# RMS-normalised block with stick-breaking attention and gated linear attention

A Trainium2 kernel in Tile, and a series of changes to it. Each change is traced through the code, then its result is given.

The kernel streams weight units of w_in and w_out through nc.sync, splits each into an F32R high part and a remainder, and sums three matmul terms per tile into four PSUM accumulators per product. Side work such as the input norm, the gate decays, both attentions and the transposes is written as Python generators, which product resumes through side.step() on a simulated clock side.t. PE keeps the order in which the code emits its matmuls, while the other engines are reordered by priority under tracked data dependencies. Tiles of a tag share a fixed number of slots, and the counter held bounds the ring tiles taken through rt. The final loop adds the residual x to the four output products and stores the sum.

## The reference

~~~python
import jax, jax.numpy as jnp
from jax import lax
import numpy as np
D_MODEL = 2048
BATCH = 1
SEQ = 512
DEPTH = 1
CHUNK = 64
QUERY_BLOCK = 128
D_MIX = D_MODEL
SB_WIDTH = D_MIX // 2
SB_HEADS = 8
SB_HEAD_DIM = SB_WIDTH // SB_HEADS
GLA_VALUE_WIDTH = D_MIX - SB_WIDTH
GLA_HEADS = 4
GLA_KEY_WIDTH = GLA_VALUE_WIDTH // 2
GLA_HEAD_K = GLA_KEY_WIDTH // GLA_HEADS
GLA_HEAD_V = GLA_VALUE_WIDTH // GLA_HEADS
GLA_GATE_RANK = 16
GLA_GATE_TAU = 16.0
NORM_EPS = 1e-6
SPLIT_SIZES = (SB_WIDTH, SB_WIDTH, SB_WIDTH, SB_WIDTH,
               GLA_KEY_WIDTH, GLA_KEY_WIDTH, GLA_VALUE_WIDTH,
               GLA_VALUE_WIDTH, GLA_GATE_RANK)
IN_WIDTH = sum(SPLIT_SIZES)
kernel_name = "hybrid_stickbreaking_gla_block"
def rms_norm(x, gain):
    xf = x.astype(jnp.float32)
    y = xf * lax.rsqrt(jnp.mean(xf * xf, axis=-1, keepdims=True) + NORM_EPS)
    return (y * gain.astype(jnp.float32)).astype(x.dtype)
def to_heads(t, n_heads):
    b, s, w = t.shape
    return t.reshape(b, s, n_heads, w // n_heads).transpose(0, 2, 1, 3)
def from_heads(t):
    b, h, s, d = t.shape
    return t.transpose(0, 2, 1, 3).reshape(b, s, h * d)
def stick_breaking_attention(q, k, v):
    _, _, s_len, d = q.shape
    scale = d ** -0.5
    outs = []
    for i in range(s_len // QUERY_BLOCK):
        start = i * QUERY_BLOCK
        end = start + QUERY_BLOCK
        qb = q[:, :, start:end].astype(jnp.float32)
        kb = k[:, :, :end].astype(jnp.float32)
        vb = v[:, :, :end].astype(jnp.float32)
        z = jnp.einsum('bhqd,bhkd->bhqk', qb, kb) * scale
        t_idx = start + jnp.arange(QUERY_BLOCK)[:, None]
        s_idx = jnp.arange(end)[None, :]
        mask = s_idx < t_idx
        log_fail = jnp.where(mask, jax.nn.log_sigmoid(-z), 0.0)
        later = lax.cumsum(log_fail, axis=3, reverse=True) - log_fail
        w = jnp.where(mask, jnp.exp(jax.nn.log_sigmoid(z) + later), 0.0)
        outs.append(jnp.einsum('bhqk,bhkd->bhqd', w, vb))
    return jnp.concatenate(outs, axis=2).astype(v.dtype)
def gated_linear_attention(q, k, v, log_alpha):
    b, h, s_len, dk = q.shape
    dv = v.shape[-1]
    n_c = s_len // CHUNK
    qf = (q.astype(jnp.float32) * dk ** -0.5).reshape(b, h, n_c, CHUNK, dk)
    kf = k.astype(jnp.float32).reshape(b, h, n_c, CHUNK, dk)
    vf = v.astype(jnp.float32).reshape(b, h, n_c, CHUNK, dv)
    cum = jnp.cumsum(log_alpha.astype(jnp.float32).reshape(b, h, n_c, CHUNK, dk), axis=3)
    q_dec = qf * jnp.exp(cum)
    k_inv = kf * jnp.exp(-cum)
    scores = jnp.einsum('bhncd,bhned->bhnce', q_dec, k_inv)
    causal = jnp.arange(CHUNK)[None, :] <= jnp.arange(CHUNK)[:, None]
    scores = jnp.where(causal, scores, 0.0)
    o_intra = jnp.einsum('bhnce,bhnev->bhncv', scores, vf)
    cum_last = cum[:, :, :, -1:, :]
    kv = jnp.einsum('bhncd,bhncv->bhndv', kf * jnp.exp(cum_last - cum), vf)
    chunk_decay = jnp.exp(cum_last[:, :, :, 0, :])
    def step(state, inp):
        dec, kv_c = inp
        return dec[..., None] * state + kv_c, state
    init = jnp.zeros((b, h, dk, dv), jnp.float32)
    _, states = lax.scan(step, init, (jnp.moveaxis(chunk_decay, 2, 0), jnp.moveaxis(kv, 2, 0)))
    states = jnp.moveaxis(states, 0, 2)
    o_inter = jnp.einsum('bhncd,bhndv->bhncv', q_dec, states)
    return (o_intra + o_inter).reshape(b, h, s_len, dv).astype(v.dtype)
def setup_inputs(seed: int = 0) -> dict:
    key = jax.random.key(seed)
    ks = jax.random.split(key, 11)
    f32 = jnp.float32
    x = jax.random.normal(ks[0], (BATCH, SEQ, D_MODEL), f32)
    norm_gain = 1.0 + 0.02 * jax.random.normal(ks[1], (DEPTH, D_MODEL), f32)
    w_in = jax.random.normal(ks[2], (DEPTH, D_MODEL, IN_WIDTH), f32) * D_MODEL ** -0.5
    sb_q_gain = 1.0 + 0.02 * jax.random.normal(ks[3], (DEPTH, SB_HEAD_DIM), f32)
    sb_k_gain = 1.0 + 0.02 * jax.random.normal(ks[4], (DEPTH, SB_HEAD_DIM), f32)
    sb_o_gain = 1.0 + 0.02 * jax.random.normal(ks[5], (DEPTH, SB_WIDTH), f32)
    gla_w_alpha = jax.random.normal(ks[6], (DEPTH, GLA_GATE_RANK, GLA_KEY_WIDTH), f32) * GLA_GATE_RANK ** -0.5
    gla_b_alpha = 0.1 * jax.random.normal(ks[7], (DEPTH, GLA_KEY_WIDTH), f32)
    gla_o_gain = 1.0 + 0.02 * jax.random.normal(ks[8], (DEPTH, GLA_VALUE_WIDTH), f32)
    w_out = jax.random.normal(ks[9], (DEPTH, D_MIX, D_MODEL), f32) * (0.5 * D_MIX ** -0.5)
    return {"x": x, "norm_gain": norm_gain, "w_in": w_in, "sb_q_gain": sb_q_gain,
            "sb_k_gain": sb_k_gain, "sb_o_gain": sb_o_gain, "gla_w_alpha": gla_w_alpha,
            "gla_b_alpha": gla_b_alpha, "gla_o_gain": gla_o_gain, "w_out": w_out}
def reference(x, norm_gain, w_in, sb_q_gain, sb_k_gain, sb_o_gain, gla_w_alpha,
              gla_b_alpha, gla_o_gain, w_out):
    offsets = np.cumsum(SPLIT_SIZES)[:-1].tolist()
    for layer in range(DEPTH):
        h = rms_norm(x, norm_gain[layer])
        proj = jnp.einsum('bsd,de->bse', h, w_in[layer])
        (sb_q, sb_k, sb_v, sb_g, gl_q, gl_k, gl_v, gl_g, gl_lr) = jnp.split(proj, offsets, axis=-1)
        q = rms_norm(to_heads(sb_q, SB_HEADS), sb_q_gain[layer])
        k = rms_norm(to_heads(sb_k, SB_HEADS), sb_k_gain[layer])
        v = to_heads(sb_v, SB_HEADS)
        a_out = stick_breaking_attention(q, k, v)
        a_out = rms_norm(a_out, sb_o_gain[layer].reshape(SB_HEADS, 1, SB_HEAD_DIM))
        a_out = from_heads(a_out) * jax.nn.silu(sb_g)
        gate_logits = jnp.einsum('bsr,rk->bsk', gl_lr, gla_w_alpha[layer]) + gla_b_alpha[layer]
        log_alpha = jax.nn.log_sigmoid(gate_logits.astype(jnp.float32)) / GLA_GATE_TAU
        b_out = gated_linear_attention(to_heads(gl_q, GLA_HEADS), to_heads(gl_k, GLA_HEADS),
                                       to_heads(gl_v, GLA_HEADS), to_heads(log_alpha, GLA_HEADS))
        b_out = rms_norm(b_out, gla_o_gain[layer].reshape(GLA_HEADS, 1, GLA_HEAD_V))
        b_out = from_heads(b_out) * jax.nn.silu(gl_g)
        mixed = jnp.concatenate([a_out, b_out], axis=-1)
        x = x + jnp.einsum('bse,ed->bsd', mixed, w_out[layer]).astype(x.dtype)
    return x
_drawn_inputs = setup_inputs
def setup_inputs(seed=0):
    import zlib
    import numpy as np
    out = dict(_drawn_inputs(seed))
    spreads = {}
    factors = {'norm_gain': 5.157,
     'sb_q_gain': 8.0,
     'sb_k_gain': 8.0,
     'sb_o_gain': 8.0,
     'gla_b_alpha': 6.373,
     'gla_o_gain': 8.0}
    for name, (base, spread) in spreads.items():
        noise = np.random.default_rng([zlib.crc32(name.encode()), seed]).standard_normal(out[name].shape)
        drawn = base * np.exp(spread * noise) if base else spread * noise
        out[name] = __import__('jax').numpy.asarray(drawn.astype(out[name].dtype))
    for name, factor in factors.items():
        out[name] = (out[name] * factor).astype(out[name].dtype)
    return out
~~~

## The kernel

This version passes the check below.

~~~python
from contextlib import ExitStack
import concourse.bass as bass
import concourse.tile as tile
from concourse import mybir
from concourse._compat import with_exitstack
F32 = mybir.dt.float32
F32R = mybir.dt.float32r
AF = mybir.ActivationFunctionType
ALU = mybir.AluOpType
PSUM = bass.MemoryType.PSUM
P = 128
S = 512
D = 2048
NK = D // P
NB = S // P
KU = 2
NU = NK // KU
NG_IN = 14
NG_OUT = 4
SBH = 8
GH = 4
RANK = 16
EPS = 1e-6
INV_TAU = 1.0 / 16.0
HD_SCALE = float(P) ** -0.5
V_NG, V_GQ, V_GK, V_GO, V_BA, V_GGO, NV = 0, 16, 17, 18, 26, 30, 38
NWK, NWT, NRING = 8, 6, 26
URGENT = 1500
LAT_W = 12.0
class Sides:
    def __init__(self):
        self.t = 0.0
        self.chains = []
    def spawn(self, gen):
        c = [gen, None, self.t]
        self.chains.append(c)
        self.advance(c)
    def advance(self, c):
        try:
            y = next(c[0])
        except StopIteration:
            self.chains.remove(c)
            return
        c[1], c[2] = (y, self.t) if callable(y) else (None, self.t + y)
    def step(self):
        for c in self.chains:
            if c[2] <= self.t and (c[1] is None or c[1]()):
                self.advance(c)
                return
    def until(self, cond):
        while not cond():
            t = self.t
            self.step()
            if self.t == t:
                self.t += 0.5
    def idle(self):
        return not self.chains
@with_exitstack
def body(ctx: ExitStack, tc: tile.TileContext, x, xT, w_in, w_lr, w_alpha, vecs, w_out, out):
    nc = tc.nc
    const = ctx.enter_context(tc.tile_pool(name="const", bufs=1))
    hpool = ctx.enter_context(tc.tile_pool(name="hpool", bufs=1))
    wpool = ctx.enter_context(tc.tile_pool(name="wpool", bufs=1))
    work = ctx.enter_context(tc.tile_pool(name="work", bufs=1))
    small = ctx.enter_context(tc.tile_pool(name="small", bufs=1))
    ring = ctx.enter_context(tc.tile_pool(name="ring", bufs=1))
    pacc = ctx.enter_context(tc.tile_pool(name="pacc", bufs=4, space=PSUM))
    pside = ctx.enter_context(tc.tile_pool(name="pside", bufs=4, space=PSUM))
    ctx.enter_context(tc.manual_schedule(engines={mybir.EngineType.PE}))
    side = Sides()
    def mm(o, l, r, **kw):
        n = r.free_size()
        slow = 4.0 if l.dtype == F32 or n < 256 else 1.0
        side.t += n * slow * 0.422e-3
        nc.tensor.matmul(o, l, r, **kw)
    def transpose(o, i):
        side.t += 0.109
        nc.tensor.transpose(o, i, ident)
    def ptile(name):
        return pside.tile([P, S], F32, name=name, tag="side")
    def wk(name, dt=F32):
        return work.tile([P, S], dt, name=name, tag="wk", bufs=NWK)
    held = [0]
    def rt(name, dt=F32):
        held[0] += 1
        assert held[0] <= NRING, name
        return ring.tile([P, S], dt, name=name, tag="ring", bufs=NRING)
    def drop(n):
        held[0] -= n
    def room(n):
        return lambda: held[0] + n <= NRING
    def spl(name):
        return work.tile([P, S], F32R, name=name, tag="spl", bufs=8)
    def sm(name, n):
        return small.tile([P, n], F32, name=name, tag=f"sm{n}", bufs=16)
    def urgent():
        return tc.high_priority(offset=URGENT)
    turn = [0]
    def evac(dst, src, scale=None):
        turn[0] ^= 1
        if turn[0]:
            if scale is None:
                nc.scalar.copy(dst, src)
            else:
                nc.scalar.activation(dst, src, AF.Copy, scale=scale)
        elif scale is None:
            nc.vector.tensor_copy(dst, src)
        else:
            nc.vector.tensor_scalar(dst, src, scale, None, ALU.mult)
    def blocked(ap, n=NB):
        return ap.rearrange("p (b c) -> p b c", b=n)
    def spread(ap, n, c):
        return ap.rearrange("p (b o) -> p b o", o=1).broadcast_to([P, n, c])
    def weight_unit(src, tag):
        with urgent():
            st = wpool.tile([P, KU, S], F32, name=f"st_{tag}", tag="st", bufs=2)
            nc.sync.dma_start(st, src)
            hi = wpool.tile([P, KU, S], F32R, name=f"hi_{tag}", tag="hi", bufs=3)
            nc.scalar.copy(hi, st)
            lo = wpool.tile([P, KU, S], F32R, name=f"lo_{tag}", tag="lo", bufs=3)
            nc.vector.tensor_tensor(lo, st, hi.bitcast(F32), ALU.subtract)
        return hi, lo
    def product(src, a_hi, a_lo, tmajor, tag, before=None):
        acc = [pacc.tile([P, S], F32, name=f"acc_{tag}_{j}", tag="acc") for j in range(4)]
        for u in range(NU):
            if before is not None:
                before(u)
            hi, lo = weight_unit(src[u], f"{tag}_{u}")
            for j in range(4):
                for i in range(KU):
                    k = u * KU + i
                    js = slice(j * P, (j + 1) * P)
                    first, last = k == 0, k == NK - 1
                    if tmajor:
                        terms = [(a_hi[k][:, js], hi[:, i, :]), (a_hi[k][:, js], lo[:, i, :]),
                                 (a_lo[k][:, js], hi[:, i, :])]
                    else:
                        terms = [(hi[:, i, js], a_hi[k]), (hi[:, i, js], a_lo[k]),
                                 (lo[:, i, js], a_hi[k])]
                    for n, (l, r) in enumerate(terms):
                        mm(acc[j], l, r, start=first and n == 0, stop=last and n == 2)
                if u < NU - 1 or j == 3:
                    side.step()
        return acc
    with urgent():
        nc.scalar.preload_act_table_set("natural_log_exp_and_others")
    vec = const.tile([P, NV], F32, name="vec")
    with urgent():
        nc.scalar.dma_start(vec, vecs)
    h_hi = [hpool.tile([P, S], F32R, name=f"h_hi{k}") for k in range(NK)]
    h_lo = [hpool.tile([P, S], F32R, name=f"h_lo{k}") for k in range(NK)]
    def load_h(u):
        with urgent():
            for k in range(u * KU, (u + 1) * KU):
                xk = ring.tile([P, S], F32, name=f"xk{k}", tag="ring", bufs=NRING)
                nc.sync.dma_start(xk, xT[k * P:(k + 1) * P, :])
                g = vec[:, V_NG + k:V_NG + k + 1]
                nc.scalar.activation(h_hi[k], xk, AF.Copy, scale=g)
                nc.vector.scalar_tensor_tensor(h_lo[k], xk, g, h_hi[k].bitcast(F32), ALU.mult, ALU.subtract)
    ident = const.tile([P, P], F32, name="ident")
    nc.gpsimd.memset(ident, 1.0)
    nc.gpsimd.affine_select(out=ident, in_=ident, compare_op=ALU.is_equal, fill=0.0,
                            base=0, pattern=[[-1, P]], channel_multiplier=1)
    runs = const.tile([P, 2 * S], F32, name="runs")
    nc.gpsimd.memset(runs, 1.0)
    nc.gpsimd.memset(runs[:, S - 1:S], 0.0)
    whole = runs[:, S:2 * S]
    rstB = runs[:, P:P + S]
    rstC = runs[:, 2 * P:2 * P + S]
    ones = runs[:, S:S + P]
    def rsqrt(v, n, tag):
        y = sm(f"y_{tag}", n)
        nc.scalar.activation(y, v, AF.Ln)
        nc.scalar.activation(y, y, AF.Exp, scale=-0.5)
        t = sm(f"t_{tag}", n)
        nc.vector.tensor_tensor(t, y, y, ALU.mult)
        nc.vector.scalar_tensor_tensor(t, t, -0.5, v, ALU.mult, ALU.mult)
        r = sm(f"r_{tag}", n)
        nc.vector.scalar_tensor_tensor(r, t, 1.5, y, ALU.add, ALU.mult)
        return r
    def rstd_of(ss, n, d, tag):
        v = sm(f"v_{tag}", n)
        nc.vector.tensor_scalar(v, ss, 1.0 / d, EPS, ALU.mult, ALU.add)
        return rsqrt(v, n, tag)
    rstd = const.tile([P, NB], F32, name="rstd")
    rstd2 = const.tile([P, NB], F32, name="rstd2")
    rbc = const.tile([P, S], F32, name="rbc")
    gqs = const.tile([P, 1], F32, name="gqs")
    gk = vec[:, V_GK:V_GK + 1]
    def x_norm():
        ss16 = sm("ssx", 16)
        for j in range(NB):
            for i in range(4):
                xt = wk(f"xt{j}_{i}")
                with urgent():
                    nc.sync.dma_start(xt, x[j * P:(j + 1) * P, i * S:(i + 1) * S])
                    nc.scalar.activation(xt, xt, AF.Square, accum_out=ss16[:, j * 4 + i:j * 4 + i + 1])
        ss4 = sm("ssx4", NB)
        nc.vector.tensor_reduce(ss4, blocked(ss16), mybir.AxisListType.X, ALU.add)
        nc.vector.tensor_copy(rstd, rstd_of(ss4, NB, D, "x"))
        nc.vector.scalar_tensor_tensor(rstd2, rstd, 1.0 / P, rstd, ALU.mult, ALU.mult)
        nc.vector.tensor_scalar(gqs, vec[:, V_GQ:V_GQ + 1], HD_SCALE, None, ALU.mult)
        dgs = []
        for j in range(NB):
            dg = work.tile([P, P], F32, name=f"dg{j}", tag="dg", bufs=2)
            nc.vector.tensor_scalar(dg, ident, rstd[:, j:j + 1], None, ALU.mult)
            dgs.append(dg)
            if j % 2:
                yield 22.0 if j == 1 else 1.0
                if j == 1:
                    ps = ptile("rbc_ps")
                for jj in (j - 1, j):
                    mm(ps[:, jj * P:(jj + 1) * P], ones, dgs[jj], start=True, stop=True)
        nc.vector.tensor_copy(rbc, ps)
        done.add("rbc")
    done = set()
    qe, ke, gm = [], [], []
    def decays():
        lr_st = wk("lr_st")
        nc.sync.dma_start(lr_st[:, 0:NK * RANK], w_lr)
        wa = rt("wa")
        nc.gpsimd.memset(wa, 0.0)
        nc.sync.dma_start(wa[0:RANK, :], w_alpha)
        nc.sync.dma_start(wa[RANK:2 * RANK, :], w_alpha)
        blk = rt("blk")
        nc.gpsimd.memset(blk, 1.0)
        nc.gpsimd.memset(blocked(blk)[:, :, 0:1], 0.0)
        lws = []
        for q in range(4):
            lw = spl(f"lr_w{q}")
            nc.gpsimd.memset(lw.bitcast(F32), 0.0)
            lw4 = blocked(lw)
            src = lr_st[:, q * 4 * RANK:(q + 1) * 4 * RANK].rearrange("p (k r) -> p k r", k=4)
            nc.scalar.copy(lw4[:, :, 0:RANK], src)
            nc.vector.tensor_tensor(lw4[:, :, RANK:2 * RANK], src, lw4[:, :, 0:RANK].bitcast(F32), ALU.subtract)
            lws.append(lw)
        yield 8.0
        yield lambda: "rbc" in done
        ps = ptile("lr_ps")
        for k in range(NK):
            w = lws[k // 4][:, (k % 4) * P:(k % 4 + 1) * P]
            mm(ps, w, h_hi[k], start=k == 0, stop=False)
            mm(ps, w, h_lo[k], start=False, stop=k == NK - 1)
            if k % 4 == 3 and k < NK - 1:
                yield 0.0
        lrT = wk("lrT")
        nc.vector.tensor_tensor(lrT, ps, rbc, ALU.mult)
        yield 2.5
        for h in range(GH):
            ps = ptile(f"lg{h}")
            mm(ps, wa[:, h * P:(h + 1) * P], lrT, start=True, stop=True)
            lg = wk(f"lgs{h}")
            nc.scalar.activation(lg, ps, AF.Identity, bias=vec[:, V_BA + h:V_BA + h + 1])
            e = wk(f"lge{h}")
            nc.scalar.activation(e, lg, AF.Abs)
            nc.scalar.activation(e, e, AF.Exp, scale=-1.0)
            nc.scalar.activation(e, e, AF.Ln, bias=1.0)
            nc.vector.scalar_tensor_tensor(lg, lg, 0.0, e, ALU.min, ALU.subtract)
            cum = e
            nc.vector.tensor_tensor_scan(cum, blk, lg, 0.0, ALU.mult, ALU.add)
            mid = blocked(cum)[:, :, 63:64]
            am = sm(f"amid{h}", NB)
            nc.scalar.activation(am.rearrange("p (b o) -> p b o", o=1), mid, AF.Exp, scale=INV_TAU)
            cp = lg
            nc.vector.tensor_tensor(blocked(cp), blocked(cum), mid.broadcast_to([P, NB, P]), ALU.subtract)
            qe_h, ke_h = rt(f"qe{h}"), rt(f"ke{h}")
            nc.scalar.activation(qe_h, cp, AF.Exp, scale=INV_TAU)
            nc.scalar.activation(ke_h, cp, AF.Exp, scale=-INV_TAU)
            g = sm(f"gm{h}", 3)
            nc.vector.tensor_tensor(g.rearrange("p (b o) -> p b o", o=1), blocked(qe_h)[:, 0:3, P - 1:P],
                                    am[:, 1:4].rearrange("p (b o) -> p b o", o=1), ALU.mult)
            nc.vector.scalar_tensor_tensor(qe_h, qe_h, HD_SCALE, rbc, ALU.mult, ALU.mult)
            nc.vector.tensor_tensor(ke_h, ke_h, rbc, ALU.mult)
            qe.append(qe_h), ke.append(ke_h), gm.append(g)
            if h == GH - 1:
                drop(2)
            if h < GH - 1:
                yield 3.0
        done.add("decays")
    def by_token(src, tag, before=None):
        acc = product(src, h_hi, h_lo, True, tag, before)
        v = []
        side.until(room(NB))
        for j in range(NB):
            t = rt(f"{tag}_{j}")
            with urgent():
                evac(t, acc[j], rstd[:, j:j + 1])
            v.append(t)
        return v
    def decayed(src, f, tag):
        acc = product(src, h_hi, h_lo, False, tag)
        r = []
        side.until(room(1))
        for h in range(GH):
            t = rt(f"{tag}d{h}")
            with urgent():
                nc.vector.tensor_tensor(t, acc[h], f[h], ALU.mult)
            drop(1)
            r.append(t)
        return r
    onT = [None] * 16
    def gla_keys(h, kin):
        yield 3.0
        yield room(1)
        ps = ptile(f"kt{h}")
        for b in range(NB - 1):
            bs = slice(b * P, (b + 1) * P)
            transpose(ps[:, bs], ki[h][:, bs])
        t = rt(f"kin{h}")
        nc.vector.tensor_copy(t[:, :3 * P], ps[:, :3 * P])
        kin[h] = t
    def gla_head(h):
        v = gv[h // 2]
        vs = slice((h % 2) * 256, (h % 2) * 256 + 256)
        yield 3.0
        yield lambda: h < 2 or onT[8 + 2 * (h - 2)] is not None
        kv0, kv1 = ptile(f"kv{h}_0"), ptile(f"kv{h}_1")
        kvs = [kv0[:, 0:256], kv0[:, 256:512], kv1[:, 0:256]]
        for b in range(3):
            mm(kvs[b], kin[h][:, b * P:(b + 1) * P], v[b][:, vs], start=True, stop=True)
        drop(1)
        m = [None]
        for b in range(3):
            t = work.tile([P, 256], F32, name=f"m{h}_{b}", tag="mst", bufs=4)
            if b == 0:
                nc.vector.tensor_scalar(t, kvs[b], gm[h][:, b:b + 1], None, ALU.mult)
            else:
                nc.vector.tensor_tensor(t, kvs[b], m[b], ALU.add)
                nc.vector.tensor_scalar(t, t, gm[h][:, b:b + 1], None, ALU.mult)
            m.append(t)
        yield 0.0
        ps = ptile(f"sc{h}")
        for b in range(NB):
            bs = slice(b * P, (b + 1) * P)
            mm(ps[:, bs], ki[h][:, bs], qd[h][:, bs], start=True, stop=True)
        drop(1)
        sc = wk(f"scT{h}")
        nc.scalar.copy(sc, ps)
        nc.gpsimd.affine_select(out=blocked(sc), in_=blocked(sc), compare_op=ALU.is_ge, fill=0.0,
                                base=0, pattern=[[0, NB], [1, P]], channel_multiplier=-1)
        yield 6.0
        ss = sm(f"sso{h}", NB)
        on = []
        for half in range(2):
            o = ptile(f"o{h}_{half}")
            for c in range(2):
                b = half * 2 + c
                bs = slice(b * P, (b + 1) * P)
                oc = o[:, c * 256:(c + 1) * 256]
                mm(oc, sc[:, bs], v[b][:, vs], start=True, stop=b == 0)
                if b > 0:
                    mm(oc, qd[h][:, bs], m[b], start=False, stop=True)
            t = wk(f"on{h}_{half}")
            evac(t, o)
            for c in range(2):
                b = half * 2 + c
                junk = work.tile([P, 256], F32, name=f"jo{h}_{b}", tag="junk", bufs=1)
                nc.scalar.activation(junk, t[:, c * 256:(c + 1) * 256], AF.Square, accum_out=ss[:, b:b + 1])
            on.append(t)
            if half == 0:
                yield 0.0
        drop(5 if h % 2 else 1)
        r = rstd_of(ss, NB, 256, f"o{h}")
        for half in range(2):
            nc.vector.tensor_tensor(blocked(on[half], 2), blocked(on[half], 2),
                                    spread(r[:, half * 2:half * 2 + 2], 2, 256), ALU.mult)
        yield 10.0
        yield room(2)
        for e in range(2):
            ps = ptile(f"ot{h}_{e}")
            for b in range(NB):
                transpose(ps[:, b * P:(b + 1) * P],
                          on[b // 2][:, (b % 2) * 256 + e * P:(b % 2) * 256 + (e + 1) * P])
            t = rt(f"gonT{h}_{e}")
            et = h * 2 + e
            evac(t, ps, vec[:, V_GGO + et:V_GGO + et + 1])
            onT[8 + et] = t
    def normed(src, gain, tag, ts):
        acc = product(src, h_hi, h_lo, True, tag)
        ns = []
        side.until(room(NB))
        ss = sm(f"ss_{tag}", 16)
        for j in range(NB):
            t = rt(f"n_{tag}{j}")
            with urgent():
                evac(t, acc[j])
            for h in range(4):
                junk = work.tile([P, P], F32, name=f"jq_{tag}{j}{h}", tag="junkq", bufs=1)
                nc.scalar.activation(junk, t[:, h * P:(h + 1) * P], AF.Square,
                                     accum_out=ss[:, j * 4 + h:j * 4 + h + 1])
            ns.append(t)
        v = sm(f"v_{tag}", 16)
        nc.vector.tensor_tensor(blocked(v), blocked(ss), spread(rstd2, NB, 4), ALU.mult)
        nc.vector.tensor_scalar(v, v, EPS, None, ALU.add)
        r = rsqrt(v, 16, tag)
        nc.vector.tensor_tensor(blocked(r), blocked(r), spread(rstd, NB, 4), ALU.mult)
        for j in range(NB):
            nc.vector.tensor_tensor(blocked(ns[j]), blocked(ns[j]), spread(r[:, j * 4:j * 4 + 4], 4, P), ALU.mult)
        def turned():
            yield 16.0
            for h in range(4):
                yield room(1)
                ps = ptile(f"T_{tag}{h}")
                for j in range(NB):
                    transpose(ps[:, j * P:(j + 1) * P], ns[j][:, h * P:(h + 1) * P])
                t = rt(f"t_{tag}{h}")
                evac(t, ps, gain)
                ts.append(t)
                yield 0.0
            drop(4)
        side.spawn(turned())
    def split(t, tag):
        hi, lo = spl(f"hi_{tag}"), spl(f"lo_{tag}")
        nc.vector.tensor_copy(hi, t)
        nc.vector.tensor_tensor(lo, t, hi.bitcast(F32), ALU.subtract)
        return hi, lo, t
    def scores(ps, q, k, tb):
        (qh, ql, qf), (kh, kl, kf) = q, k
        if tb == 0:
            mm(ps, qf[:, 0:P], kf[:, 0:P], start=True, stop=True)
            return
        ts, n = slice(tb * P, (tb + 1) * P), (tb + 1) * P
        mm(ps, qh[:, ts], kh[:, :n], start=True, stop=False)
        mm(ps, qh[:, ts], kl[:, :n], start=False, stop=False)
        mm(ps, ql[:, ts], kh[:, :n], start=False, stop=True)
    def weights(ps, diag, rst, tag, w):
        e = wk(f"e_{tag}")
        nc.scalar.activation(e, ps, AF.Abs)
        nc.scalar.activation(e, e, AF.Exp, scale=-1.0)
        nc.scalar.activation(e, e, AF.Ln, bias=1.0)
        sp = e
        nc.vector.scalar_tensor_tensor(sp, ps, 0.0, e, ALU.max, ALU.add)
        for d in diag:
            ds = slice(d * P, (d + 1) * P)
            nc.gpsimd.affine_select(out=sp[:, ds], in_=sp[:, ds], compare_op=ALU.is_gt, fill=0.0,
                                    base=0, pattern=[[-1, P]], channel_multiplier=1)
        cs = wk(f"cs_{tag}")
        nc.vector.tensor_tensor_scan(cs[:, ::-1], rst[:, ::-1], sp[:, ::-1], 0.0, ALU.mult, ALU.add)
        nc.vector.tensor_tensor(cs, ps, cs, ALU.subtract)
        for d in diag:
            ds = slice(d * P, (d + 1) * P)
            nc.gpsimd.affine_select(out=cs[:, ds], in_=cs[:, ds], compare_op=ALU.is_gt, fill=-1e30,
                                    base=0, pattern=[[-1, P]], channel_multiplier=1)
        nc.scalar.activation(cs, cs, AF.Exp)
        yield LAT_W
        pt = ptile(f"wT_{tag}")
        for b in range(4):
            bs = slice(b * P, (b + 1) * P)
            transpose(pt[:, bs], cs[:, bs])
        evac(w, pt)
    live = [0, 0]
    def attention(g, qT, kT, v):
        yield lambda: len(kT) == 4 and len(qT) == 4 and len(v) == 4
        def bank(ps, diag, rst, tag, ready):
            live[0] += 1
            live[1] += 1
            w = work.tile([P, S], F32, name=f"w_{tag}", tag="wT", bufs=NWT)
            yield from weights(ps, diag, rst, tag, w)
            live[0] -= 1
            ready.append(w)
        def blocks(w, lo, n):
            return [w[:, (lo + i) * P:(lo + i + 1) * P] for i in range(n)]
        def outs(h, n, c, ab):
            yield lambda: len(c) == 1 and len(ab) == 2
            yield 2.5
            wts = [blocks(ab[1], 3, 1), blocks(c[0], 2 * n, 2), blocks(ab[1], 0, 3), blocks(ab[0], 0, 4)]
            yield from head_out(h, wts, v, 2 + n)
        free = lambda: live[0] < 3 and live[1] < NWT
        for hp in range(2):
            qk = []
            for n in range(2):
                h = 2 * hp + n
                qk.append((split(qT[h], f"q{g}{h}"), split(kT[h], f"k{g}{h}")))
            yield 4.0
            yield free
            ps = ptile(f"zC{g}{hp}")
            for n in range(2):
                scores(ps[:, n * 256:(n + 1) * 256], *qk[n], 1)
            c = []
            side.spawn(bank(ps, [1, 3], rstC, f"C{g}{hp}", c))
            for n in range(2):
                t = f"{g}{hp}{n}"
                ab = []
                yield free
                ps = ptile(f"zA{t}")
                scores(ps, *qk[n], 3)
                side.spawn(bank(ps, [3], whole, f"A{t}", ab))
                yield free
                ps = ptile(f"zB{t}")
                scores(ps[:, 0:384], *qk[n], 2)
                scores(ps[:, 384:512], *qk[n], 0)
                drop(2)
                side.spawn(bank(ps, [2, 3], rstB, f"B{t}", ab))
                side.spawn(outs(4 * g + 2 * hp + n, n, c, ab))
    def head_out(h, wts, v, frees):
        hs = slice((h % 4) * P, (h % 4 + 1) * P)
        ps = ptile(f"a{h}")
        ss = sm(f"ssa{h}", 4)
        for tb in range(NB):
            ts = slice(tb * P, (tb + 1) * P)
            for sb in range(tb + 1):
                mm(ps[:, ts], wts[tb][sb], v[sb][:, hs], start=sb == 0, stop=sb == tb)
        live[1] -= frees
        if h % 4 == 3:
            drop(4)
        an = wk(f"an{h}")
        evac(an, ps)
        for tb in range(NB):
            junk = work.tile([P, P], F32, name=f"ja{h}{tb}", tag="junkq", bufs=1)
            nc.scalar.activation(junk, an[:, tb * P:(tb + 1) * P], AF.Square, accum_out=ss[:, tb:tb + 1])
        r = rstd_of(ss, 4, P, f"a{h}")
        nc.vector.tensor_tensor(blocked(an), blocked(an), spread(r, NB, P), ALU.mult)
        yield 9.0
        yield room(1)
        pt = ptile(f"aT{h}")
        for tb in range(NB):
            ts = slice(tb * P, (tb + 1) * P)
            transpose(pt[:, ts], an[:, ts])
        t = rt(f"aonT{h}")
        evac(t, pt, vec[:, V_GO + h:V_GO + h + 1])
        onT[h] = t
    def start(u):
        load_h(u)
        if u == 3:
            side.spawn(x_norm())
        elif u == 4:
            side.spawn(decays())
    gv = [by_token(w_in[10], "gv0", start)]
    gv.append(by_token(w_in[11], "gv1"))
    ki = decayed(w_in[9], ke, "gk")
    kin = [None] * GH
    for h in range(GH):
        side.spawn(gla_keys(h, kin))
    qd = decayed(w_in[8], qe, "gq")
    for h in range(GH):
        side.spawn(gla_head(h))
    for g in range(2):
        qT, kT, v = [], [], []
        normed(w_in[0 + g], gqs, f"q{g}", qT)
        normed(w_in[2 + g], gk, f"k{g}", kT)
        side.spawn(attention(g, qT, kT, v))
        v.extend(by_token(w_in[4 + g], f"sv{g}"))
    m_hi, m_lo = [None] * 16, [None] * 16
    for gi, e0 in ((12, 8), (13, 12), (6, 0), (7, 4)):
        acc = product(w_in[gi], h_hi, h_lo, False, f"g{gi}")
        for j in range(4):
            et = e0 + j
            z = wk(f"gz{et}")
            with urgent():
                nc.vector.tensor_tensor(z, acc[j], rbc, ALU.mult)
            e = wk(f"ge{et}")
            nc.scalar.activation(e, z, AF.Abs)
            nc.scalar.activation(e, e, AF.Exp, scale=-1.0)
            nc.scalar.activation(e, e, AF.Ln, bias=1.0)
            nc.vector.scalar_tensor_tensor(e, z, 0.0, e, ALU.min, ALU.subtract)
            nc.scalar.activation(e, e, AF.Exp)
            nc.vector.tensor_tensor(e, z, e, ALU.mult)
            assert onT[et] is not None, et
            nc.vector.tensor_tensor(e, e, onT[et], ALU.mult)
            drop(1)
            hi = rt(f"mh{et}", F32R)
            lo = rt(f"ml{et}", F32R) if et >= 8 else spl(f"ml{et}")
            nc.scalar.copy(hi, e)
            nc.vector.tensor_tensor(lo, e, hi.bitcast(F32), ALU.subtract)
            m_hi[et], m_lo[et] = hi, lo
    assert side.idle()
    order = [8, 9, 10, 11, 12, 13, 14, 15, 0, 1, 2, 3, 4, 5, 6, 7]
    mh, ml = [m_hi[i] for i in order], [m_lo[i] for i in order]
    for g in range(NG_OUT):
        cs = slice(g * S, (g + 1) * S)
        xr = []
        def residual(u):
            if 2 <= u < 2 + NB:
                j = u - 2
                t = wk(f"xr{g}_{j}")
                tc.keep_in_program_order(nc.sync.dma_start(t, x[j * P:(j + 1) * P, cs]))
                xr.append(t)
        acc = product(w_out[g], mh, ml, True, f"o{g}", residual)
        for j in range(NB):
            with urgent():
                nc.vector.tensor_tensor(xr[j], acc[j], xr[j], ALU.add)
            nc.scalar.dma_start(out[j * P:(j + 1) * P, cs], xr[j])
def _tiled(w, order=None):
    import numpy as np
    n = w.shape[1] // S
    t = w.reshape(NK, P, n, S)
    if order is not None:
        t = t[order]
    t = t.reshape(NU, KU, P, n, S).transpose(3, 0, 2, 1, 4)
    return np.ascontiguousarray(t)
def kernel(x, norm_gain, w_in, sb_q_gain, sb_k_gain, sb_o_gain, gla_w_alpha,
           gla_b_alpha, gla_o_gain, w_out):
    import numpy as np
    import concourse.bacc as bacc
    from concourse.bass_utils import run_bass_kernel_spmd
    a = np.asarray
    w = a(w_in)[0]
    rows = [a(norm_gain)[0].reshape(16, P), a(sb_q_gain)[0].reshape(1, P), a(sb_k_gain)[0].reshape(1, P),
            a(sb_o_gain)[0].reshape(8, P), a(gla_b_alpha)[0].reshape(4, P), a(gla_o_gain)[0].reshape(8, P)]
    arrays = {
        "x": np.ascontiguousarray(a(x)[0]),
        "xT": np.ascontiguousarray(a(x)[0].T),
        "w_in": _tiled(w[:, :NG_IN * S]),
        "w_lr": np.ascontiguousarray(w[:, NG_IN * S:].reshape(NK, P, RANK).transpose(1, 0, 2)),
        "w_alpha": np.ascontiguousarray(a(gla_w_alpha)[0]),
        "vecs": np.ascontiguousarray(np.concatenate(rows, 0).T),
        "w_out": _tiled(a(w_out)[0], list(range(8, 16)) + list(range(8))),
    }
    nc = bacc.Bacc("TRN2", target_bir_lowering=False, num_devices=1)
    args = [nc.dram_tensor(f"in_{k}", v.shape, mybir.dt.from_np(v.dtype), kind="ExternalInput").ap()
            for k, v in arrays.items()]
    o = nc.dram_tensor("out_0", (S, D), F32, kind="ExternalOutput").ap()
    with tile.TileContext(nc) as tc:
        body(tc, *args, o)
    r = run_bass_kernel_spmd(nc, [{f"in_{k}": v for k, v in arrays.items()}], core_ids=[0])
    return r.results[0]["out_0"].reshape(1, S, D)
~~~

## The check

Each version is built for the chip and then run in the instruction-level simulator with its race detector on. The run must end, and the outputs must be finite and agree with the reference within bounds. A version can fail by a data race (a PSUM bank conflict among them), a semaphore race, a deadlock, NaN or inf, wrong values, a read of memory that it has not written, or a refusal by the build. The simulator fills memory that was never written with NaN and refuses most reads of bytes that still belong to an earlier tile. Tile gives a tile its slot at its first write; tiles of one tag take their slots in the order in which the code first writes them, while other ready work may be reordered; a deadlock over slots is found when the kernel is built.

## Change 1, to the kernel above

~~~diff
--- before.py
+++ after.py
@@ -568,18 +568,13 @@
     mh, ml = [m_hi[i] for i in order], [m_lo[i] for i in order]
     for g in range(NG_OUT):
         cs = slice(g * S, (g + 1) * S)
-        xr = []
-        def residual(u):
-            if 2 <= u < 2 + NB:
-                j = u - 2
-                t = wk(f"xr{g}_{j}")
-                tc.keep_in_program_order(nc.sync.dma_start(t, x[j * P:(j + 1) * P, cs]))
-                xr.append(t)
-        acc = product(w_out[g], mh, ml, True, f"o{g}", residual)
+        acc = product(w_out[g], mh, ml, True, f"o{g}")
         for j in range(NB):
+            xr = wk(f"xr{g}_{j}")
+            tc.keep_in_program_order(nc.sync.dma_start(xr, x[j * P:(j + 1) * P, cs]))
             with urgent():
-                nc.vector.tensor_tensor(xr[j], acc[j], xr[j], ALU.add)
-            nc.scalar.dma_start(out[j * P:(j + 1) * P, cs], xr[j])
+                nc.vector.tensor_tensor(xr, acc[j], xr, ALU.add)
+            nc.sync.dma_start(out[j * P:(j + 1) * P, cs], xr)
 def _tiled(w, order=None):
     import numpy as np
     n = w.shape[1] // S
~~~

The change moves the residual loads from inside the output product to after it and issues the output stores from nc.sync instead of nc.scalar. Two things are to be checked: whether each pinned load of xr can get its wk slot without waiting on work queued behind it on nc.sync, and whether every acc[j] is read before the next product overwrites its pacc slot.

The tag "wk" has NWK = 8 slots, and each group writes four xr tiles. The eight wk tiles before the loop are the gz and ge tiles of the w_in[7] gate product; their readers on nc.scalar and nc.vector need accumulators, rbc, onT tiles and slots for mh and ml, none of which waits for the loop. The xr tiles of g = 0 and g = 1 take those eight slots. A tile of g = 2 or g = 3 takes a slot of group g - 2, whose last reader is `nc.sync.dma_start(out[j * P:(j + 1) * P, cs], xr)`. That store stands ahead of the pinned load in the code and waits only for its own add. The next product's weight loads stand behind the load, and no wk slot depends on them.

The tag "acc" has 4 slots, and product takes all four. Each tile is read once, by `nc.vector.tensor_tensor(xr, acc[j], xr, ALU.add)`. The next group's first matmul into a slot waits for that add to release it. The add waits for its xr load, and that load needs nothing of the next product.

Verdict: it passes the check.

Result: the version passed the check.

## Change 2, to the kernel above

~~~diff
--- before.py
+++ after.py
@@ -27,6 +27,7 @@
 NWK, NWT, NRING = 8, 6, 26
 URGENT = 1500
 LAT_W = 12.0
+LAT_O = 12.0
 class Sides:
     def __init__(self):
         self.t = 0.0
@@ -111,21 +112,23 @@
         return ap.rearrange("p (b c) -> p b c", b=n)
     def spread(ap, n, c):
         return ap.rearrange("p (b o) -> p b o", o=1).broadcast_to([P, n, c])
-    def weight_unit(src, tag):
+    def weight_unit(src, tag, fine=False):
         with urgent():
             st = wpool.tile([P, KU, S], F32, name=f"st_{tag}", tag="st", bufs=2)
-            nc.sync.dma_start(st, src)
             hi = wpool.tile([P, KU, S], F32R, name=f"hi_{tag}", tag="hi", bufs=3)
-            nc.scalar.copy(hi, st)
             lo = wpool.tile([P, KU, S], F32R, name=f"lo_{tag}", tag="lo", bufs=3)
-            nc.vector.tensor_tensor(lo, st, hi.bitcast(F32), ALU.subtract)
+            parts = [slice(i, i + 1) for i in range(KU)] if fine else [slice(0, KU)]
+            for p in parts:
+                nc.sync.dma_start(st[:, p, :], src[:, p, :])
+                nc.scalar.copy(hi[:, p, :], st[:, p, :])
+                nc.vector.tensor_tensor(lo[:, p, :], st[:, p, :], hi[:, p, :].bitcast(F32), ALU.subtract)
         return hi, lo
     def product(src, a_hi, a_lo, tmajor, tag, before=None):
         acc = [pacc.tile([P, S], F32, name=f"acc_{tag}_{j}", tag="acc") for j in range(4)]
         for u in range(NU):
             if before is not None:
                 before(u)
-            hi, lo = weight_unit(src[u], f"{tag}_{u}")
+            hi, lo = weight_unit(src[u], f"{tag}_{u}", fine=tag == "gv0" and u == 0)
             for j in range(4):
                 for i in range(KU):
                     k = u * KU + i
@@ -243,9 +246,14 @@
             mm(ps, w, h_lo[k], start=False, stop=k == NK - 1)
             if k % 4 == 3 and k < NK - 1:
                 yield 0.0
-        lrT = wk("lrT")
-        nc.vector.tensor_tensor(lrT, ps, rbc, ALU.mult)
-        yield 2.5
+        lst = wk("lr_f")
+        nc.vector.tensor_tensor(lst[0:32, :], ps[0:32, :], rbc[0:32, :], ALU.mult)
+        lrT = wk("lrT", F32R)
+        nc.gpsimd.memset(lrT.bitcast(F32), 0.0)
+        nc.scalar.copy(lrT[0:32, :], lst[0:32, :])
+        nc.scalar.copy(lrT[64:96, :], lst[0:32, :])
+        nc.vector.tensor_tensor(lrT[32:64, :], lst[0:32, :], lrT[0:32, :].bitcast(F32), ALU.subtract)
+        yield 6.0
         for h in range(GH):
             ps = ptile(f"lg{h}")
             mm(ps, wa[:, h * P:(h + 1) * P], lrT, start=True, stop=True)
@@ -510,7 +518,7 @@
             nc.scalar.activation(junk, an[:, tb * P:(tb + 1) * P], AF.Square, accum_out=ss[:, tb:tb + 1])
         r = rstd_of(ss, 4, P, f"a{h}")
         nc.vector.tensor_tensor(blocked(an), blocked(an), spread(r, NB, P), ALU.mult)
-        yield 9.0
+        yield LAT_O
         yield room(1)
         pt = ptile(f"aT{h}")
         for tb in range(NB):
@@ -521,9 +529,9 @@
         onT[h] = t
     def start(u):
         load_h(u)
-        if u == 3:
+        if u == 5:
             side.spawn(x_norm())
-        elif u == 4:
+        elif u == 6:
             side.spawn(decays())
     gv = [by_token(w_in[10], "gv0", start)]
     gv.append(by_token(w_in[11], "gv1"))
@@ -546,8 +554,13 @@
         for j in range(4):
             et = e0 + j
             z = wk(f"gz{et}")
-            with urgent():
-                nc.vector.tensor_tensor(z, acc[j], rbc, ALU.mult)
+            if j % 2:
+                with urgent():
+                    nc.scalar.copy(z, acc[j])
+                nc.vector.tensor_tensor(z, z, rbc, ALU.mult)
+            else:
+                with urgent():
+                    nc.vector.tensor_tensor(z, acc[j], rbc, ALU.mult)
             e = wk(f"ge{et}")
             nc.scalar.activation(e, z, AF.Abs)
             nc.scalar.activation(e, e, AF.Exp, scale=-1.0)
~~~

The change splits weight_unit into optional parts, builds lrT as stacked F32R pieces, starts x_norm and decays later, and evacuates half the gate accumulators on nc.scalar. Two things are to be checked: whether wa and lrT agree in dtype and in the rows they fill for their matmul, and whether decays has filled ke and qe before decayed reads them.

`wa = rt("wa")` takes the default dt=F32; w_alpha fills rows 0:16 and 16:32, and the memset leaves the other 96 rows zero. lrT is now `wk("lrT", F32R)`. So `mm(ps, wa[:, h * P:(h + 1) * P], lrT, start=True, stop=True)` has a float32 stationary operand and a float32r moving one, and the build accepts no matmul in which only one operand is float32r. The lr_ps matmuls before it pair F32R lws with F32R h_hi and h_lo, so the h = 0 matmul is the first mixed one.

The rows are a second fault: the remainder in lrT[32:64] and the copy in lrT[64:96] meet zero rows of wa, which leaves only rounded logits. That would show as values in a run, while the dtypes are compared when the matmul is emitted.

x_norm sleeps from 25.9 to 47.9 and decays is spawned at 31.1, so "rbc" is set and the heads are reached inside gv1's product, well ahead of decayed's reads of ke and qe. The h = 0 matmul stops the build there.

Verdict: the build refuses it.

Result: the version was refused by the build.

~~~text
AssertionError: matmul: lhsT has dtype dt.float32 and rhs dt.float32r; when either input is float32 or float32r both must have the same dtype (the compiler back end fails NEFF generation with NCC_IBIR034 "Mixing of 32-bit and non-32-bit Matmult inputs not supported"); tensor_copy one operand into a tile of the other's dtype
  line 49, in step: self.advance(c)
  line 41, in advance: y = next(c[0])
  line 259, in decays: mm(ps, wa[:, h * P:(h + 1) * P], lrT, start=True, stop=True)
  line 76, in mm: nc.tensor.matmul(o, l, r, **kw)
~~~

## Change 3, on top of change 1

~~~diff
--- before.py
+++ after.py
@@ -154,6 +154,8 @@
             for k in range(u * KU, (u + 1) * KU):
                 xk = ring.tile([P, S], F32, name=f"xk{k}", tag="ring", bufs=NRING)
                 nc.sync.dma_start(xk, xT[k * P:(k + 1) * P, :])
+                if k == 0:
+                    nc.scalar.dma_start(vec, vecs)
                 g = vec[:, V_NG + k:V_NG + k + 1]
                 nc.scalar.activation(h_hi[k], xk, AF.Copy, scale=g)
                 nc.vector.scalar_tensor_tensor(h_lo[k], xk, g, h_hi[k].bitcast(F32), ALU.mult, ALU.subtract)
@@ -192,9 +194,8 @@
         for j in range(NB):
             for i in range(4):
                 xt = wk(f"xt{j}_{i}")
-                with urgent():
-                    nc.sync.dma_start(xt, x[j * P:(j + 1) * P, i * S:(i + 1) * S])
-                    nc.scalar.activation(xt, xt, AF.Square, accum_out=ss16[:, j * 4 + i:j * 4 + i + 1])
+                nc.sync.dma_start(xt, x[j * P:(j + 1) * P, i * S:(i + 1) * S])
+                nc.scalar.activation(xt, xt, AF.Square, accum_out=ss16[:, j * 4 + i:j * 4 + i + 1])
         ss4 = sm("ssx4", NB)
         nc.vector.tensor_reduce(ss4, blocked(ss16), mybir.AxisListType.X, ALU.add)
         nc.vector.tensor_copy(rstd, rstd_of(ss4, NB, D, "x"))
@@ -206,7 +207,7 @@
             nc.vector.tensor_scalar(dg, ident, rstd[:, j:j + 1], None, ALU.mult)
             dgs.append(dg)
             if j % 2:
-                yield 22.0 if j == 1 else 1.0
+                yield 30.0 if j == 1 else 1.0
                 if j == 1:
                     ps = ptile("rbc_ps")
                 for jj in (j - 1, j):
@@ -234,7 +235,7 @@
             nc.scalar.copy(lw4[:, :, 0:RANK], src)
             nc.vector.tensor_tensor(lw4[:, :, RANK:2 * RANK], src, lw4[:, :, 0:RANK].bitcast(F32), ALU.subtract)
             lws.append(lw)
-        yield 8.0
+        yield 40.0
         yield lambda: "rbc" in done
         ps = ptile("lr_ps")
         for k in range(NK):
@@ -519,13 +520,9 @@
         t = rt(f"aonT{h}")
         evac(t, pt, vec[:, V_GO + h:V_GO + h + 1])
         onT[h] = t
-    def start(u):
-        load_h(u)
-        if u == 3:
-            side.spawn(x_norm())
-        elif u == 4:
-            side.spawn(decays())
-    gv = [by_token(w_in[10], "gv0", start)]
+    side.spawn(x_norm())
+    side.spawn(decays())
+    gv = [by_token(w_in[10], "gv0", load_h)]
     gv.append(by_token(w_in[11], "gv1"))
     ki = decayed(w_in[9], ke, "gk")
     kin = [None] * GH
~~~

The change adds a second load of vec in load_h, spawns x_norm and decays before the first product, lengthens their delays, and makes the x_norm loads non-urgent. Two things are to be checked: whether every read of vec is ordered correctly against both loads, and whether load_h has written every h_hi[k] and h_lo[k] by the time decays issues its lr_ps matmuls.

Two `nc.scalar.dma_start(vec, vecs)` write vec with the same bytes. The first stands ahead of every reader, including the gqs line, which spawn emits before load_h(0). The second, at k == 0, stands after the gqs read and before the reads of `g`. The Trainium skill, in "DMA: Bandwidth & Descriptors", states that one queue does not order two DMAs' writes, so the order rests on the tracked dependencies: the second load waits for the first load and for the gqs read, and the activations on `g` wait for the second load. Every reader has a finished load in front of it.

A weight unit is 24 matmuls of 0.216, or 5.19 of side.t. x_norm sleeps to 30.0 and sets "rbc" at step 25. decays sleeps to 40.0. load_h(7), which writes pairs 14 and 15, runs before unit 7 at 36.3 + 0.9 = 37.2. That unit's only step comes at 42.3, where decays takes up its "rbc" condition, and the lr_ps matmuls follow in gv1's product. All 16 pairs h_hi[k] and h_lo[k] precede them in the code.

Verdict: it passes the check.

Result: the version passed the check.

## Change 4, on top of change 3

~~~diff
--- before.py
+++ after.py
@@ -145,8 +145,6 @@
     with urgent():
         nc.scalar.preload_act_table_set("natural_log_exp_and_others")
     vec = const.tile([P, NV], F32, name="vec")
-    with urgent():
-        nc.scalar.dma_start(vec, vecs)
     h_hi = [hpool.tile([P, S], F32R, name=f"h_hi{k}") for k in range(NK)]
     h_lo = [hpool.tile([P, S], F32R, name=f"h_lo{k}") for k in range(NK)]
     def load_h(u):
@@ -565,13 +563,18 @@
     mh, ml = [m_hi[i] for i in order], [m_lo[i] for i in order]
     for g in range(NG_OUT):
         cs = slice(g * S, (g + 1) * S)
-        acc = product(w_out[g], mh, ml, True, f"o{g}")
+        xr = []
+        def residual(u):
+            if 2 <= u < 2 + NB:
+                j = u - 2
+                t = wk(f"xr{g}_{j}")
+                tc.keep_in_program_order(nc.sync.dma_start(t, x[j * P:(j + 1) * P, cs]))
+                xr.append(t)
+        acc = product(w_out[g], mh, ml, True, f"o{g}", residual)
         for j in range(NB):
-            xr = wk(f"xr{g}_{j}")
-            tc.keep_in_program_order(nc.sync.dma_start(xr, x[j * P:(j + 1) * P, cs]))
             with urgent():
-                nc.vector.tensor_tensor(xr, acc[j], xr, ALU.add)
-            nc.sync.dma_start(out[j * P:(j + 1) * P, cs], xr)
+                nc.vector.tensor_tensor(xr[j], acc[j], xr[j], ALU.add)
+            nc.scalar.dma_start(out[j * P:(j + 1) * P, cs], xr[j])
 def _tiled(w, order=None):
     import numpy as np
     n = w.shape[1] // S
~~~

The change removes the early load of vec, leaving the one in load_h, and returns the residual loads to the product loop and the output stores to nc.scalar. Two things are to be checked: whether the four pinned xr loads per group get wk slots without a cyclic wait, and whether the load of vec precedes every read of it, x_norm's gqs included.

Each group loads four xr tiles at u = 2 to 5 of its own product, into the 8 slots of "wk". The tiles of g = 0 and g = 1 take the slots of the eight gz and ge tiles of the w_in[7] gate product, whose readers precede the loop. Those of g = 2 and g = 3 take slots of group g - 2, released by stores on nc.scalar that follow the adds of a finished product. No slot waits for a later transfer on nc.sync, so these loads close no circle.

`side.spawn(x_norm())` calls advance at once and runs the generator to its first yield, at j == 1. On that way it emits `nc.vector.tensor_scalar(gqs, vec[:, V_GQ:V_GQ + 1], HD_SCALE, None, ALU.mult)`. Only afterwards does `gv = [by_token(w_in[10], "gv0", load_h)]` reach load_h(0), which holds the sole remaining load of vec. In code order the read comes first. The load must therefore wait for that read, however urgent it is, while the read waits for no load. gqs is computed from bytes of vec that nothing has written.

Verdict: it reads memory that it has not written, or goes out of bounds.

Result: the version read memory that it had not written, or went out of bounds.

~~~text
RuntimeError: Attempt to read data for sbuf tensor vec_82 (id: 6) accessed memory that's uninitialized
~~~

## Change 5, to the kernel above

This one passes the check and is taken as given; a later change starts from it.

~~~diff
--- before.py
+++ after.py
@@ -111,14 +111,16 @@
         return ap.rearrange("p (b c) -> p b c", b=n)
     def spread(ap, n, c):
         return ap.rearrange("p (b o) -> p b o", o=1).broadcast_to([P, n, c])
-    def weight_unit(src, tag):
+    def weight_unit(src, tag, fine=False):
         with urgent():
             st = wpool.tile([P, KU, S], F32, name=f"st_{tag}", tag="st", bufs=2)
-            nc.sync.dma_start(st, src)
             hi = wpool.tile([P, KU, S], F32R, name=f"hi_{tag}", tag="hi", bufs=3)
-            nc.scalar.copy(hi, st)
             lo = wpool.tile([P, KU, S], F32R, name=f"lo_{tag}", tag="lo", bufs=3)
-            nc.vector.tensor_tensor(lo, st, hi.bitcast(F32), ALU.subtract)
+            parts = [slice(i, i + 1) for i in range(KU)] if fine else [slice(0, KU)]
+            for p in parts:
+                nc.sync.dma_start(st[:, p, :], src[:, p, :])
+                nc.scalar.copy(hi[:, p, :], st[:, p, :])
+                nc.vector.tensor_tensor(lo[:, p, :], st[:, p, :], hi[:, p, :].bitcast(F32), ALU.subtract)
         return hi, lo
     def product(src, a_hi, a_lo, tmajor, tag, before=None):
         acc = [pacc.tile([P, S], F32, name=f"acc_{tag}_{j}", tag="acc") for j in range(4)]
~~~

## Change 6, to the kernel above

~~~diff
--- before.py
+++ after.py
@@ -192,9 +192,8 @@
         for j in range(NB):
             for i in range(4):
                 xt = wk(f"xt{j}_{i}")
-                with urgent():
-                    nc.sync.dma_start(xt, x[j * P:(j + 1) * P, i * S:(i + 1) * S])
-                    nc.scalar.activation(xt, xt, AF.Square, accum_out=ss16[:, j * 4 + i:j * 4 + i + 1])
+                nc.sync.dma_start(xt, x[j * P:(j + 1) * P, i * S:(i + 1) * S])
+                nc.scalar.activation(xt, xt, AF.Square, accum_out=ss16[:, j * 4 + i:j * 4 + i + 1])
         ss4 = sm("ssx4", NB)
         nc.vector.tensor_reduce(ss4, blocked(ss16), mybir.AxisListType.X, ALU.add)
         nc.vector.tensor_copy(rstd, rstd_of(ss4, NB, D, "x"))
@@ -521,7 +520,7 @@
         onT[h] = t
     def start(u):
         load_h(u)
-        if u == 3:
+        if u == 2:
             side.spawn(x_norm())
         elif u == 4:
             side.spawn(decays())
~~~

The change takes the x_norm loads and squares out of high priority and spawns x_norm one weight unit earlier. Two things are to be checked: whether load_h has written every h_hi[k] and h_lo[k] before decays, released by "rbc", multiplies by it, and whether the xt tiles can pass through the wk slots without a cyclic wait against the urgent work.

x_norm is spawned at side.t = 2 × 5.186 = 10.37 and sleeps 22.0, so it resumes at step 25 (32.41) and sets "rbc" at step 26. decays, waiting on "rbc" since step 23, gets step 27. Steps 25 to 28 lie in unit 6. Its matmul loop stops at `yield 0.0` after every four k, so steps 27 and 28 use h_hi[0] to h_hi[7], written by load_h(0) to load_h(3). load_h(7) runs before unit 7; that unit's single step takes k = 8 to 11, and the first step of gv1's product takes 12 to 15. Each pair is written in the code ahead of its matmuls.

Sixteen xt tiles pass through 8 wk slots. A tile has one load and one Square, so the ninth load waits only for an earlier Square, and a Square waits only for its own load. The urgent load_h and weight_unit use the tags "ring", "st", "hi" and "lo". An urgent instruction without a slot is not ready and lets other ready work pass. The rbc_ps matmuls hold PE for the Squares, but no Square needs PE.

Verdict: it passes the check.

Result: the version passed the check.

## Change 7, on top of change 3

~~~diff
--- before.py
+++ after.py
@@ -32,20 +32,23 @@
         self.t = 0.0
         self.chains = []
     def spawn(self, gen):
-        c = [gen, None, self.t]
-        self.chains.append(c)
-        self.advance(c)
-    def advance(self, c):
-        try:
-            y = next(c[0])
-        except StopIteration:
-            self.chains.remove(c)
-            return
-        c[1], c[2] = (y, self.t) if callable(y) else (None, self.t + y)
-    def step(self):
-        for c in self.chains:
-            if c[2] <= self.t and (c[1] is None or c[1]()):
-                self.advance(c)
+        self.chains.append([gen, None, self.t])
+    def step(self, budget=1):
+        for c in list(self.chains):
+            gen, cond, ready = c
+            if ready > self.t or (cond is not None and not cond()):
+                continue
+            try:
+                y = next(gen)
+            except StopIteration:
+                self.chains.remove(c)
+                continue
+            if callable(y):
+                c[1], c[2] = y, self.t
+            else:
+                c[1], c[2] = None, self.t + y
+            budget -= 1
+            if budget == 0:
                 return
     def until(self, cond):
         while not cond():
@@ -145,8 +148,6 @@
     with urgent():
         nc.scalar.preload_act_table_set("natural_log_exp_and_others")
     vec = const.tile([P, NV], F32, name="vec")
-    with urgent():
-        nc.scalar.dma_start(vec, vecs)
     h_hi = [hpool.tile([P, S], F32R, name=f"h_hi{k}") for k in range(NK)]
     h_lo = [hpool.tile([P, S], F32R, name=f"h_lo{k}") for k in range(NK)]
     def load_h(u):
~~~

The change makes spawn queue a generator without advancing it, rewrites step around a budget, and leaves load_h's copy as the only load of vec. Two things are to be checked: whether live still bounds the score banks and wT tiles in flight when bank's increments run after spawn returns, and whether the load of vec comes before every read of it.

spawn now only appends, so bank's `live[0] += 1` and `live[1] += 1` run when step first reaches that chain. attention stands in chains ahead of its banks, and step serves the first chain that can go. For g = 0 attention passes the first free test of hp = 1 once three of the five hp = 0 banks have ended: live is [2, 5], which passes `live[0] < 3 and live[1] < NWT`. No new bank runs in between, so the test passes five times and emits zC01, zA010, zB010, zA011 and zB011. The tag "side" has 4 slots, so zB011 needs one of the first four back.

As attention ends, step goes on to the older outs of head 0, which emits the a0 matmuls and writes an0; e_C01 is written later. Tiles of "wk" are first written in code order, so e_C01 waits for an0, an0 for the a0 matmuls, and those stand behind zB011 in PE's kept order. zB011 waits for one of zC01, zA010, zB010 and zA011, each read only by a bank that writes its wk tiles no earlier than e_C01: the circle closes.

vec is sound: x_norm first runs in a step after load_h(0) has emitted the load.

Verdict: it deadlocks.

Result: the version deadlocked.

~~~text
DeadlockException: Deadlock detected!
Tile hi_k1_1_3284 (needed by I-3285, InstTensorCopy from kernel.py::122) is waiting for a slot of tag 'hi' of pool 'wpool' (bufs=3); all of that tag's slots are held by hi_k1_0_3197, hi_q1_6_2984, hi_q1_7_3073.
Tile st_k1_3_3393 (needed by I-3394, InstDMACopy from kernel.py::120) is waiting for a slot of tag 'st' of pool 'wpool' (bufs=2); all of that tag's slots are held by st_k1_1_3282, st_k1_2_3351.
Tile zB011_3015 (needed by I-3016, InstMatmult from kernel.py::78) is waiting for a slot of tag 'side' of pool 'pside' (bufs=4); all of that tag's slots are held by zA010_2978, zA011_3005, zB010_2994, zC01_2965.
If the tiles on a line above must be live at the same time, raise bufs= for their tag or give some of them another tag.
  line 606, in kernel: with tile.TileContext(nc) as tc:
~~~

## Change 8, on top of change 6

~~~diff
--- before.py
+++ after.py
@@ -205,7 +205,7 @@
             nc.vector.tensor_scalar(dg, ident, rstd[:, j:j + 1], None, ALU.mult)
             dgs.append(dg)
             if j % 2:
-                yield 22.0 if j == 1 else 1.0
+                yield 30.0 if j == 1 else 1.0
                 if j == 1:
                     ps = ptile("rbc_ps")
                 for jj in (j - 1, j):
@@ -520,7 +520,7 @@
         onT[h] = t
     def start(u):
         load_h(u)
-        if u == 2:
+        if u == 3:
             side.spawn(x_norm())
         elif u == 4:
             side.spawn(decays())
~~~

The change moves the spawn of x_norm back to u == 3 and lengthens its wait before the rbc_ps matmuls from 22.0 to 30.0. Two things are to be checked: whether decays, which waits for "rbc", has filled ke and qe before decayed reads them, and whether both dg slots are released in time for the later pair of diagonals.

x_norm is spawned at side.t = 15.6 and sleeps 30.0, to 45.6, while gv0's product ends at 41.5. Its two resumptions therefore fall on steps 4 and 5 of gv1's product, and the second adds "rbc". decays has been waiting on that since gv0's step 23. Steps 6 to 9 emit the lr_ps matmuls, the yield of 2.5 follows, and the four heads come at steps 11, 14, 17 and 20 of the 29. `decayed(w_in[9], ke, "gk")` reads f[h] after the product that follows, and qe is read one product later still. Of x_norm's results gv0's own evacuation needs only rstd, which is emitted at the spawn.

The tag "dg" has bufs=2. dg0 and dg1 are written at the spawn, and the matmuls jj = 0 and 1, their only readers, are emitted before the loop reaches j = 2. dg2 and dg3 wait for those two matmuls to release the slots. The matmuls jj = 2 and 3 come later on PE, so the earlier pair never stands behind them. The tensor_scalar that writes a dg reads ident and rstd alone.

Verdict: it passes the check.

Result: the version passed the check.

## Change 9, to the kernel above

~~~diff
--- before.py
+++ after.py
@@ -218,10 +218,14 @@
     def decays():
         lr_st = wk("lr_st")
         nc.sync.dma_start(lr_st[:, 0:NK * RANK], w_lr)
-        wa = rt("wa")
-        nc.gpsimd.memset(wa, 0.0)
-        nc.sync.dma_start(wa[0:RANK, :], w_alpha)
-        nc.sync.dma_start(wa[RANK:2 * RANK, :], w_alpha)
+        wst = wk("wa_st")
+        nc.sync.dma_start(wst[0:RANK, :], w_alpha)
+        nc.sync.dma_start(wst[RANK:2 * RANK, :], w_alpha)
+        wa = rt("wa", F32R)
+        nc.gpsimd.memset(wa.bitcast(F32), 0.0)
+        nc.scalar.copy(wa[0:32, :], wst[0:32, :])
+        nc.scalar.copy(wa[32:64, :], wst[0:32, :])
+        nc.vector.tensor_tensor(wa[64:96, :], wst[0:32, :], wa[0:32, :].bitcast(F32), ALU.subtract)
         blk = rt("blk")
         nc.gpsimd.memset(blk, 1.0)
         nc.gpsimd.memset(blocked(blk)[:, :, 0:1], 0.0)
~~~

The change stages w_alpha in wst and makes wa an F32R tile that holds two rounded copies and a remainder in separate row groups. Two things are to be checked: whether the dtypes of wa and lrT are a pair that their matmul accepts, and whether rows 32:96 of wa meet rows of lrT that hold the matching terms.

wa is now `rt("wa", F32R)`. lrT is untouched: `lrT = wk("lrT")` takes the default dt=F32 and is written by `nc.vector.tensor_tensor(lrT, ps, rbc, ALU.mult)`. In `mm(ps, wa[:, h * P:(h + 1) * P], lrT, start=True, stop=True)` the stationary operand is float32r and the moving one float32, a pair that the build does not accept. The matmuls ahead of it in decays use lws, h_hi and h_lo, all F32R, so h = 0 is the first place where the two types meet. It is reached when side.step() resumes decays after "rbc" and the four lr_ps steps.

In the rows lies a second fault. Each lw is cleared and filled only in columns 0:RANK and RANK:2 * RANK of its blocks, so ps, and with it lrT, is zero in rows 32:128. The second rounded copy in wa[32:64] and the remainder in wa[64:96] multiply zeros, and w_alpha enters rounded only. That would show only in computed values. The dtypes are compared when the matmul is emitted, so the kernel never gets as far as a run.

Verdict: the build refuses it.

Result: the version was refused by the build.

~~~text
AssertionError: matmul: lhsT has dtype dt.float32r and rhs dt.float32; when either input is float32 or float32r both must have the same dtype (the compiler back end fails NEFF generation with NCC_IBIR034 "Mixing of 32-bit and non-32-bit Matmult inputs not supported"); tensor_copy one operand into a tile of the other's dtype
  line 48, in step: self.advance(c)
  line 40, in advance: y = next(c[0])
  line 255, in decays: mm(ps, wa[:, h * P:(h + 1) * P], lrT, start=True, stop=True)
  line 75, in mm: nc.tensor.matmul(o, l, r, **kw)
~~~

## Change 10, on top of change 5

~~~diff
--- before.py
+++ after.py
@@ -27,6 +27,7 @@
 NWK, NWT, NRING = 8, 6, 26
 URGENT = 1500
 LAT_W = 12.0
+LAT_O = 12.0
 class Sides:
     def __init__(self):
         self.t = 0.0
@@ -512,7 +513,7 @@
             nc.scalar.activation(junk, an[:, tb * P:(tb + 1) * P], AF.Square, accum_out=ss[:, tb:tb + 1])
         r = rstd_of(ss, 4, P, f"a{h}")
         nc.vector.tensor_tensor(blocked(an), blocked(an), spread(r, NB, P), ALU.mult)
-        yield 9.0
+        yield LAT_O
         yield room(1)
         pt = ptile(f"aT{h}")
         for tb in range(NB):
@@ -523,9 +524,9 @@
         onT[h] = t
     def start(u):
         load_h(u)
-        if u == 3:
+        if u == 5:
             side.spawn(x_norm())
-        elif u == 4:
+        elif u == 6:
             side.spawn(decays())
     gv = [by_token(w_in[10], "gv0", start)]
     gv.append(by_token(w_in[11], "gv1"))
@@ -548,8 +549,13 @@
         for j in range(4):
             et = e0 + j
             z = wk(f"gz{et}")
-            with urgent():
-                nc.vector.tensor_tensor(z, acc[j], rbc, ALU.mult)
+            if j % 2:
+                with urgent():
+                    nc.scalar.copy(z, acc[j])
+                nc.vector.tensor_tensor(z, z, rbc, ALU.mult)
+            else:
+                with urgent():
+                    nc.vector.tensor_tensor(z, acc[j], rbc, ALU.mult)
             e = wk(f"ge{et}")
             nc.scalar.activation(e, z, AF.Abs)
             nc.scalar.activation(e, e, AF.Exp, scale=-1.0)
~~~

The change spawns x_norm and decays two weight units later, lengthens head_out's wait to LAT_O, and evacuates odd gate accumulators through nc.scalar before the multiply by rbc. Two things are to be checked: whether onT[et] is set for every et when the gate loop reaches it, and whether decays has filled ke and qe before decayed reads them.

Each product costs 41.5 of side.t in its own matmuls and calls side.step() 29 times. The gla_head chains are spawned before the w_in[0] product, and onT[8] is first read after the w_in[12] product, seven products later. attention for g = 0 has its v before w_in[1] and six products until onT[0] to onT[3] are read. For g = 1 it has four gate products, 116 steps, before onT[4] is read. It needs 13 resumptions of attention, 10 of bank and 16 of outs, 39 in all, and LAT_O adds 3.0 to each head's wait. The odd gate tiles receive the same product with rbc, in two instructions.

x_norm sleeps from 25.9 to 47.9, and gv0's product ends at 41.5, so steps 5 and 6 of gv1's product set "rbc". decays, spawned at 31.1, is waiting for it by then. Steps 7 to 10 emit the lr_ps matmuls, and the heads follow at steps 12, 15, 18 and 21. ke and qe are full inside gv1; decayed reads ke after the w_in[9] product and qe after w_in[8].

Verdict: it passes the check.

Result: the version passed the check.
